# A change to a kernel

A Trainium2 kernel in raw Bass. Each change is traced through the code before it is run; then its result is given, and at the end why.

## The inputs

From the reference program:

~~~python
D_MODEL = 1024
BATCH = 1
SEQ = 256
DEPTH = 2
D_MIX = D_MODEL
D_RG = D_MIX // 2
RG_BLOCKS = 8
RG_BLOCK_W = D_RG // RG_BLOCKS
CONV_W = 4
RG_C = 8.0
GLA_HEADS = 4
GLA_VD = D_MIX - D_RG
GLA_KD = GLA_VD // 2
GLA_DK = GLA_KD // GLA_HEADS
GLA_DV = GLA_VD // GLA_HEADS
GLA_RANK = 16
GLA_TAU = 16.0
GLA_CHUNK = 64
D_IN = 2 * D_RG + 2 * GLA_KD + 2 * GLA_VD + GLA_RANK
D_FF = 2816
N_EXPERTS = 8
TOP_K = 2
N_DENSE = (DEPTH + 1) // 2
N_MOE = DEPTH // 2
EPS = 1e-6
CHUNK = 64
Q_BLOCK = 128
MLA_HEADS = 8
Q_LORA = 384
KV_LORA = 256
QK_NOPE = 64
QK_ROPE = 32
V_HEAD = 64
ROPE_THETA = 10000.0
MLSTM_HEADS = 8
MLSTM_HEAD_DIM = 64
MLSTM_W = MLSTM_HEADS * MLSTM_HEAD_DIM
MLSTM_CONV = 4
FFN_CONV = 3
MLA_W = MLA_HEADS * V_HEAD
IN_SIZES = (Q_LORA, KV_LORA, QK_ROPE,
            MLSTM_W, MLSTM_W, MLSTM_W, MLSTM_W,
            MLSTM_HEADS, MLSTM_HEADS,
            D_MODEL, D_MODEL)
IN_COLS = sum(IN_SIZES)
_drawn_inputs = setup_inputs
def setup_inputs(seed=0):
    out = dict(first_inputs(seed))
    for name, value in second_inputs(seed + 1).items():
        if name != "x":
            out[name + "_2"] = value
    return out
def setup_inputs(seed=0):
    import zlib
    import numpy as np
    out = dict(_drawn_inputs(seed))
    spreads = {}
    factors = {'rg_conv_b': 4.186,
     'rg_ba': 8.0,
     'rg_bx': 8.0,
     'gla_bg': 3.702,
     'gla_norm_g': 3.716,
     'norm_mix_w_2': 8.0,
     'q_norm_w_2': 8.0,
     'kv_norm_w_2': 8.0,
     'mlstm_conv_b_2': 64.0,
     'mlstm_head_norm_w_2': 8.0,
     'norm_ffn_w_2': 5.994,
     'ffn_conv_b_2': 6.382,
     'final_norm_w_2': 8.128}
    for name, (base, spread) in spreads.items():
        noise = np.random.default_rng([zlib.crc32(name.encode()), seed]).standard_normal(out[name].shape)
        drawn = base * np.exp(spread * noise) if base else spread * noise
        out[name] = __import__('jax').numpy.asarray(drawn.astype(out[name].dtype))
    for name, factor in factors.items():
        out[name] = (out[name] * factor).astype(out[name].dtype)
    return out
~~~

## The kernel

This version passes the check below. Parts that the changes do not touch are left out, as marked.

~~~python
import itertools
from collections import Counter
from contextlib import ExitStack
import numpy as np
import concourse.bass as bass
from concourse import mybir
F32 = mybir.dt.float32
F32R = mybir.dt.float32r
I32 = mybir.dt.int32
U32 = mybir.dt.uint32
ALU = mybir.AluOpType
ACT = mybir.ActivationFunctionType
AX_X = mybir.AxisListType.X
P = 128
T = 256
TB = T // P
DM = 1024
KB = DM // P
EPS = 1e-6
DFF = 2816
EXPERTS = 8
CHUNK_COLS = 256
CHUNKS = DFF // CHUNK_COLS
MODS = 6 * KB
MOD_ENDS = (2 * KB, 4 * KB, 5 * KB, MODS)
RING = 6
# ... lines 27 to 32 stand in the diff
ADA_AT = [1, 2, 1, 2, 1, 2] + [1] * 15 + [0]
BIG_NEG = -1.0e30
ROPE_THETA = 10000.0
# ... lines 36 to 40 left out
C_ONES, C_IDENT, C_PAIR, C_GLA, C_CAUSAL, C_CHUNKMASK, C_SWAP, C_RESET, C_LT, C_INV, C_RANK = (
# ... lines 42 to 53 left out
first_in x_in c_psum route_ready htok_psum htok_sb ada_done ada_used ang atok_psum attT_psum attT_sb att_exp
att_max att_norm att_psum att_y b_ready c8_ready c_act conv1 conv2 conv_a conv_last conv_v cq_sb cq_sq
cqn cqstd cqsum_psum down_done em_row exps_sb flow_sb g_ready gated gates_sb gbc_ready gelu_done gelu_sb
gm_sb h_ready hm_ready k_sb kend_psum kend_sb kr_sb kt_sb lf_abs lf_exp m_rows mb_psum mod_psum mult_sb
norm_mul norm_sq norm_std norm_sum o_psum outT_psum out_sb params q_sb qkm_sb qr_sb rgchain_v rgchain_m
ri_psum rope_ready scores_psum silu_done sp_exp states_sb stored u_ready units_used up_done v_sb
# ... lines 60 to 66 stand in the diff
MOE_CHUNKS = -(-DFF // MOE_WIDE)
MOE_HI = 4
F0 = {"dense": 0, "conv0": FFN_FB, "conv1": 2 * FFN_FB}
def expert_units():
    full = MOE_CHUNKS - 1
    def ups(c):
        return [(w, c, part) for part in range(2 if c < full else 1) for w in ("w1", "w3")]
    def downs(c):
        return [("w2", c, part) for part in range(2 if c < full else 1)]
    units = ups(0)
    for c in range(1, MOE_CHUNKS):
        units += ups(c) + downs(c - 1)
    return units + downs(full)
EXPERT_UNITS = expert_units()
N_UNITS = len(EXPERT_UNITS)
# ... lines 82 to 91 left out
def constants():
# ... lines 93 to 103 left out
    half = r % 32
# ... lines 105 to 111 left out
    c[:, C_RANK:C_RANK + P] = np.arange(1, P + 1)
# ... lines 113 to 117 left out
def unit_plan():
    order = []
    for li in range(2):
# ... lines 121 to 123 left out
        if li == 0:
            order += [(w, 0, c) for c in range(CHUNKS) for w in ("w1", "w3", "w2")]
        else:
            order += [("moe", e, i) for e in range(EXPERTS) for i in range(N_UNITS)]
# ... lines 128 to 136 left out
    plan, earlier, split, holder, count, wide = {}, {}, {}, {}, [0] * RING, 0
    for pos, key in enumerate(order):
        mixing = key[0] in MIX
        if pos == 0 or mixing != (order[pos - 1][0] in MIX):
            slot = {"rgx": 1, "kr": key[1]}.get(key[0], MIX_RING)
        count[slot] += {"kr": 4, "if": 2, "uqn": 3, "uqr": 12, "ukv": 4}.get(key[0], 1)
        plan[key], earlier[key] = (slot, count[slot], pos), holder.get(slot)
        holder[slot] = key
        if key[0] in SPLIT:
            if key[0] in ("flow", "if"):
                split[key] = (len(split), None, 2)
            else:
                buffer = wide % 2
                split[key] = (len(split), holder.get(MIX_RING + buffer), buffer)
                holder[MIX_RING + buffer] = key
                wide += 1
        slot = (slot + 1) % (MIX_RING if mixing else RING)
    return order, plan, earlier, split
def two_blocks(nc, d, out):
    order, plan, earlier, split = unit_plan()
# ... lines 157 to 161 left out
    MOE0, MOE_SLOT = plan[("moe", 0, 0)][2], plan[("moe", 0, 0)][0]
    ctx = ExitStack()
    with ctx:
        def sb(name, shape, dt=F32):
            return ctx.enter_context(nc.sbuf_tensor(name, shape, dt))
        def sem(name):
            return ctx.enter_context(nc.semaphore(name))
        at = {}
        def sb_at(name, shape):
            at[name] = -(-nc.sbuf_base // 32) * 32
# ... lines 172 to 178 stand in the diff
        sel = sb("sel", [8, 12 * P])
        vcol = sb("vcol", [P, 8, P])
        gate_w = sb_at("gate_w", [P, 2, 2, 4, P])
        wg2 = sb("wg2", [16, 2, T])
        router = sb("router", [P, KB, EXPERTS])
        gate_b = sb("gate_b", [8, 2, 2])
        c_col = sb("c_col", [P, 2, KB])
        mod = sb("mod", [P, MODS])
        scale_a = sb("scale_a", [P, 2, KB])
        small = sb("small", [P, 256])
        rope_cos = sb("rope_cos", [P, T])
        rope_sin = sb("rope_sin", [P, T])
        route = sb("route", [1, 1], I32)
        gate_rows = sb_at("gate_rows", [8, len(GATE_ROWS), T])
        arena = sb_at("arena", [P, 14592])
        bank = [ctx.enter_context(nc.psum_tensor(f"bank{i}", [P, 512], F32)) for i in range(8)]
        def region(start, cols):
            return arena[:, start:start + cols]
        ones = const[:, C_ONES:C_ONES + P]
        ident = const[:, C_IDENT:C_IDENT + P]
# ... lines 199 to 201 left out
        ada_full = [sem(f"ada_full{i}") for i in range(ADA_SLOTS)]
# ... lines 203 to 210 left out
        def unit_width(key):
            return {"flow": 16, "if": 16, "kr": P}.get(key[0], P if key[0] == "cq" and key[2] else 256)
        def split_parts(key):
            n = KB // 2 * unit_width(key)
            return plan[key][0], mix_hi[split[key][2]], (slice(0, n), slice(n, 2 * n))
        def slot_view(key, kbs, width):
            sl = ring[:, plan[key][0], 0:kbs * width]
            return sl.rearrange("p (k f) -> p k f", k=kbs)
        def ffn_src(names3, li, c):
            w1, w3, w2 = names3
            cs = slice(c * CHUNK_COLS, (c + 1) * CHUNK_COLS)
            return (rows(w1)[:, :, cs], rows(w3)[:, :, cs], rows(w2[cs, :]))
# ... lines 223 to 239 left out
        def rounded(name, shape, place, col=0):
            return nc.alloc_sbuf_tensor_at(name, shape, F32R, offset=at[place] + 4 * col)
        h_hi = rounded("h_hi", [P, KB, T], "arena", 4352)
        h_low = rounded("h_low", [P, KB, T], "h")
        w_hi = [rounded(f"w_hi{i}", [P, SLOT], "arena", c)[:, :] for i, c in enumerate((7424, 9472, 11520, 0))]
        w_low = rounded("w_low", [P, RING, SLOT], "ring")
        mix_hi = [rounded(f"mix_hi{i}", [P, SLOT], "ring", (MIX_RING + i) * SLOT)[:, :] for i in range(2)]
        mix_hi.append(rounded("mix_hi_small", [P, KB * 16], "arena", 13824)[:, :])
        mix_h_hi = rounded("mix_h_hi", [P, KB, T], "ada_acc")
        hidden_hi = rounded("hidden_hi", [P, 2, T], "arena", 3584)
        hidden_low = rounded("hidden_low", [P, 2, T], "arena", 2560)
        even = rounded("down_hi_even", [P, DM], "arena", 13568)
        down_hi_ffn = (even, rounded("down_hi_ffn", [P, DM], "arena", 6400))
        down_hi_conv = (even, rounded("down_hi_conv", [P, DM], "gate_w"))
# ... lines 254 to 265 stand in the diff
        y_low = [rounded("y_low0", [P, 512], "gate_rows", DM), rounded("y_low1", [P, 512], "arena", 13824)]
        MD = {n: region(*v) for n, v in dict(
            hidden=(6144, 2048), act=(8192, 1024), gates_t=(9216, 256), gbc=(9472, 2048)).items()}
        SQUARES2, MEAN2, STD2 = region(8192, KB * T), region(2560, T), region(2816, T)
        hidden = region(2560, 512).rearrange("p (i t) -> p i t", i=2)
        def grow(name):
# ... lines 272 to 277 stand in the diff
        def param_loads():
            rows_in = PARAM_ROWS.rearrange("p (k f) -> p k f", k=8)
            first = [(c_rows[0:KB, :], d["c"][0].rearrange("(r f) -> r f", f=P)),
                     (c_rows[KB:2 * KB, :], d["c_2"][0].rearrange("(r f) -> r f", f=P)),
                     (const[:, 0:C_PAIR], d["const_table"][:, 0:C_PAIR])]
            loads = [(sel[:, :], d["const_sel"])]
            def pack(i, row, vec):
# ... lines 285 to 289 left out
                loads.append((rows_in[row:row + n // P, i, :], src))
# ... lines 291 to 306 left out
            later = [(const[:, C_PAIR:], d["const_table"][:, C_PAIR:]),
                     (rope_sin[:, :].bitcast(I32), d["positions_2"].to_broadcast([P, T]))]
            later.append((router[:, :, :], rows(d["router_w"][0])))
            for li in range(2):
                later.append((wg2[:, li, :], d["gla_wg2"][li]))
                for n in range(2):
                    later.append((gate_b[:, li, n:n + 1],
                                  d["mlstm_gate_b_2"][li, 8 * n:8 * n + 8].unsqueeze(1)))
            for li in range(2):
                for g, name in enumerate(("rg_wa", "rg_wx")):
                    for hh in range(2):
                        r = slice(64 * hh, 64 * hh + 64)
                        src = d[name][li].rearrange("(b two) d e -> two d b e", two=2)[hh]
                        later.append((gate_w[r, li, g, :, r], src))
# ... lines 321 to 326 left out
        def _(sp):
            def load(key, dst, src):
                if earlier[key] is not None:
                    sp.wait_ge(s["units_used"], plan[earlier[key]][2] + 1)
# ... lines 331 to 335 left out
            for key in loads_in_order:
# ... lines 337 to 350 left out
                if key == ("rgx", 0, 0):
                    sp.wait_ge(s["ada_used"], KB - ADA_SLOTS)
# ... lines 353 to 364 left out
                elif kind in ("w1", "w3", "w2", "u1", "u3", "u2"):
# ... lines 366 to 371 left out
                    load(key, slot_view(key, *((KB, 256) if w < 2 else (2, DM))), srcs[w])
                elif kind == "cq":
                    width = 256 if j == 0 else 128
                    load(key, slot_view(key, KB, width), win2[li][:, :, 256 * j:256 * j + width])
# ... lines 376 to 398 left out
                elif kind == "ukv":
                    dst = slot_view(key, 2, DM).rearrange("p k (w h f) -> p k w h f", w=2, h=8)
# ... lines 401 to 407 left out
            for tb in range(TB):
                sp.wait_ge(s["out_sb"], 2 * (tb + 1))
                sp.dma_start(out[0, tb * P:(tb + 1) * P, :], region(2560 + tb * DM, DM)).then_inc(s["stored"], 16)
            sp.wait_ge(s["stored"], 16 * TB)
        @block.gpsimd
        def _(pool):
# ... lines 414 to 422 stand in the diff
                pool.dma_start(ada_in[:, slot, :], w[kb * P:(kb + 1) * P, j * SLOT:(j + 1) * SLOT])\
                    .then_inc(ada_full[slot], 16)
        @block.tensor
        def _(pe):
# ... lines 427 to 436 left out
            def mm(out, lhsT, rhs, start=True, stop=True, inc=None, shared=False):
                ins = nc.tensor.matmul(out, lhsT, rhs, start=start, stop=stop, skip_group_check=shared)
                if inc is not None:
                    ins.then_inc(s[inc], 1)
                elif owed:
                    ins.then_inc(s["units_used"], owed.pop())
                return ins
            def arrive(key):
                slot, count, _ = plan[key]
                pe.wait_ge(slot_full[slot], 16 * count)
            def project(key, b, kbs, moving, blocks, width=256, col=0, per_kb=None, inc=None):
                arrive(key)
                w = slot_view(key, kbs, width)
                for i in range(blocks):
                    m = min(P, width - i * P)
# ... lines 452 to 457 left out
                owed.append(1)
            def split_views(key):
                slot, hi, _ = split_parts(key)
                width = unit_width(key)
                return [w[:, 0:KB * width].rearrange("p (k f) -> p k f", k=KB) for w in (hi, w_low[:, slot, :])]
            def project_first(*units):
                def each(body):
                    for n, (key, b, blocks) in enumerate(units):
                        hi, low = split_views(key)
                        for i in range(blocks):
                            c = slice(i * P, min((i + 1) * P, unit_width(key)))
# ... lines 469 to 487 left out
            def project_split(key, b, blocks, cols=P, parts=None):
                hi, low = split_views(key)
# ... lines 490 to 501 left out
            def tokens_split(key, outs):
                hi, low = split_views(key)
# ... lines 504 to 909 left out
            def up_split(chunk, slots, fb2, b, first=False):
                cols = slice(fb2 * P, (fb2 + 1) * P)
                his = [w_hi[(2 * chunk + w) % 4].rearrange("p (k f) -> p k f", k=KB) for w in range(2)]
                def high(w):
# ... lines 914 to 932 left out
            def down_split(slot, fb2, n, w_hi2, first, last):
                low = w_low[:, slot, :].rearrange("p (k f) -> p k f", k=2)
                for k in range(KB):
                    cols = slice(k * P, (k + 1) * P)
# ... lines 937 to 941 left out
            def ffn(kind, li, f0, beside=None):
                for b in range(8):
                    fill(b, readers=b // 4)
                for f in range(FFN_FB + 1):
                    if f < FFN_FB:
# ... lines 947 to 953 left out
                        if fb2 == 1:
                            owed.append(2)
                    if f >= 1:
# ... lines 957 to 962 left out
                        if fb2 == 1:
                            owed.append(1)
            def moe_route():
# ... lines 966 to 968 left out
                for kb in range(KB):
                    need("h_ready")
                    for tb in range(TB):
# ... lines 972 to 975 left out
                for tb in range(TB):
# ... lines 977 to 983 left out
                upto = const[:, C_CAUSAL:C_CAUSAL + P]
# ... lines 985 to 988 left out
                mm(bank[1][:, 16:24], ones, m0, stop=False)
                mm(bank[1][:, 16:24], ones, m1, start=False, inc="routing_psum")
# ... lines 991 to 1009 stand in the diff
                    ins = nc.tensor.transpose(bank[1][0:8, tb * P:(tb + 1) * P], small[:, 64 + tb * 8:72 + tb * 8],
                                              ident)
                ins.then_inc(s["routing_psum"], 1)
                need("gates_sb")
                for e in range(EXPERTS):
                    mm(bank[2 + e // 2][:, (e % 2) * T:(e % 2 + 1) * T], sel[:, e * P:(e + 1) * P],
                       MD["gates_t"][0:8, :], inc="dn_psum" if e % 2 else None)
# ... lines 1017 to 1030 stand in the diff
                    if 0 in pairs:
                        pe.wait_ge(s["moe_spread_t"], e + 1)
                        pe.wait_ge(s["moe_y_low"], e + 1)
# ... lines 1034 to 1041 left out
                def turn(q):
                    blocks = chunk_blocks(q % MOE_CHUNKS)
                    pe.wait_ge(s["moe_hid"], q + 1)
# ... lines 1045 to 1047 left out
                    ins.then_inc(s["moe_turned"], 1)
                def up_unit(n, e, w, c, part):
                    q = e * MOE_CHUNKS + c
                    out = bank[2 * (q % 2) + (w == "w3")]
                    slot = (MOE_SLOT + n) % RING
                    width = chunk_blocks(c) * P
                    kbs = SLOT // width
                    hi = moe_w_hi[n % MOE_HI].rearrange("p (k f) -> p k f", k=kbs)
                    low = w_low[:, slot, :].rearrange("p (k f) -> p k f", k=kbs)
                    if w == "w1" and part == 0 and q >= 2:
                        pe.wait_ge(s["moe_ht_lo"], q - 1)
# ... lines 1059 to 1070 stand in the diff
                    slot = (MOE_SLOT + n) % RING
                    hi = moe_w_hi[n % MOE_HI].rearrange("p (k f) -> p k f", k=2)
                    low = w_low[:, slot, :].rearrange("p (k f) -> p k f", k=2)
                    first, last = c == 0, c == MOE_CHUNKS - 1
                    if part == 0:
                        pe.wait_ge(s["moe_ht_lo"], q + 1)
# ... lines 1077 to 1079 left out
                    for i in range(2):
                        cols = slice((2 * part + i) * P, (2 * part + i + 1) * P)
                        for half in range(2):
                            f = slice(half * 512, (half + 1) * 512)
                            mm(bank[4 + half][:, :], ht_hi[q % 2][:, cols], hi[:, i, f],
                               start=(first and part == 0 and i == 0), stop=False)
                            mm(bank[4 + half][:, :], ht_low[q % 2][:, cols], hi[:, i, f], start=False, stop=False)
                    pe.wait_ge(s["moe_lo"], n + 1)
                    for i in range(2):
                        cols = slice((2 * part + i) * P, (2 * part + i + 1) * P)
                        for half in range(2):
                            f = slice(half * 512, (half + 1) * 512)
# ... lines 1092 to 1098 stand in the diff
                        if w == "w2":
                            down_unit(n, e, c, part)
                            if part == 0 and c < MOE_CHUNKS - 1:
                                turn(q + 1)
                        else:
                            up_unit(n, e, w, c, part)
                            if c == 1 and part == 0 and w == "w3":
                                turn(q - 1)
                            if c == 0 and w == "w3" and e >= 1:
# ... lines 1108 to 1115 stand in the diff
                pe.wait_ge(s["ada_done"], 5)
                modulation(0, 0, 2 * KB)
            def moe_dense():
                PAIR_BLOCKS = 2 * FFN_FB
                pe.sem_inc(s["dn_down"], 1)
                def unit(pair, i, u):
                    n = i * N_UNITS + u
                    slot, count, _ = plan[("moe", i, u)]
                    pe.wait_ge(slot_full[slot], pair * (2 * N_UNITS // RING * 16) + count * 16)
                    return (MOE_SLOT + n) % RING
                def dense_up(pair, i, c, units):
                    wide = chunk_blocks(c) * P == MOE_WIDE
                    for j in range(chunk_blocks(c)):
                        idx = i * FFN_FB + c * 4 + j
                        pe.wait_ge(s["moe_hid"], pair * PAIR_BLOCKS + (idx + 1))
                        for w in range(2):
                            for kb in range(KB):
# ... lines 1133 to 1136 left out
                                wv = ring[:, (MOE_SLOT + i * N_UNITS + u) % RING, :].rearrange("p (k f) -> p k f", k=kbs)
# ... lines 1138 to 1140 left out
                    owed.append(len(units))
                def dense_down(pair, i, c, units, first, last):
                    for j in range(chunk_blocks(c)):
# ... lines 1144 to 1147 left out
                        pe.wait_ge(s["moe_hid"], pair * PAIR_BLOCKS + (idx + 5))
                        wv = ring[:, (MOE_SLOT + i * N_UNITS + u) % RING, :].rearrange("p (k f) -> p k f", k=2)
# ... lines 1150 to 1154 left out
                    owed.append(len(units))
                where = {}
                for u, (w, c, part) in enumerate(EXPERT_UNITS):
                    where.setdefault((w == "w2", c), []).append(u)
                def expert(pair, i, first=False, last=False):
                    dense_up(pair, i, 0, where[(False, 0)])
                    for c in range(1, MOE_CHUNKS):
# ... lines 1162 to 1164 left out
                    if i:
                        pe.wait_ge(s["dn_down"], pair * PAIR_BLOCKS + (PAIR_BLOCKS + 1))
                        while owed:
                            pe.sem_inc(s["units_used"], owed.pop())
# ... lines 1169 to 1235 left out
        def _(act):
# ... lines 1237 to 1251 left out
            def func(out, in_, f, **kw):
                return nc.scalar.activation(out, in_, f, **kw)
# ... lines 1254 to 1267 left out
            def used(key):
                act.wait_ge(s["units_used"], plan[key][2] + 1)
            def high(key):
                slot, hi, halves = split_parts(key)
                there = split[key][1]
                act.wait_ge(slot_full[slot], 16 * plan[key][1])
                for half, cols in enumerate(halves):
# ... lines 1275 to 1278 left out
                    func(hi[:, cols], ring[:, slot, cols], ACT.Copy).then_inc(s["split_hi"], 1)
# ... lines 1280 to 1284 left out
            def split_high(kind, li, chunk):
                if chunk < CHUNKS:
                    for w in range(2):
                        slot, count, _ = plan[(kind + "13"[w], li, chunk)]
                        act.wait_ge(slot_full[slot], 16 * count)
                        func(w_hi[(2 * chunk + w) % 4], ring[:, slot, :], ACT.Copy).then_inc(s["split_hi"], 1)
            def down_rows_high(kind, li, f, f0):
                slot, count, _ = plan[(kind + "2", li, f // 2)]
                if f % 2 == 0:
                    act.wait_ge(slot_full[slot], 16 * count)
                if f >= 2:
                    act.wait_ge(s["down_done"], f0 + f - 1)
                func((down_hi_ffn if kind == "w" else down_hi_conv)[f % 2][:, :],
                     ring[:, slot, (f % 2) * DM:(f % 2 + 1) * DM], ACT.Copy).then_inc(s["rows_hi"], 1)
            def hidden_high(f, f0):
                act.wait_ge(s["g_ready"], f0 + f + 1)
                func(hidden_hi[:, f % 2, :], hidden[:, f % 2, :], ACT.Copy).then_inc(s["down_hi"], 1)
# ... lines 1302 to 1555 left out
            def moe_high(n):
                slot, count, _ = plan[("moe", n // N_UNITS, n % N_UNITS)]
                act.wait_ge(slot_full[slot], 16 * count)
                if n >= MOE_HI:
                    act.wait_ge(s["units_used"], MOE0 + n - MOE_HI + 1)
                func(moe_w_hi[n % MOE_HI], ring[:, slot, :], ACT.Copy).then_inc(s["moe_hi"], 1)
            def moe_route():
                for n in range(2):
                    moe_high(n)
                for b in range(4):
                    need("htok_psum")
                    func(htok_hi[:, b // 2, (b % 2) * 512:(b % 2 + 1) * 512], bank[2 + b][:, :], ACT.Copy)\
# ... lines 1568 to 1572 left out
            def moe_dense():
                for j in range(4):
                    need("dn_psum")
                    func(MD["gbc"][:, j * 512:(j + 1) * 512], bank[2 + j][:, :], ACT.Copy)\
                        .then_inc(s["gbc_ready"], 1)
                for idx in range(EXPERTS * FFN_FB):
                    act.wait_ge(s["dn_psum"], 4 + idx + 1)
                    if idx >= 4:
                        act.wait_ge(s["moe_hid"], idx + 1)
                    i = idx % 4
                    func(MD["act"][:, i * T:(i + 1) * T], bank[(idx % (2 * FFN_FB)) % 4][:, 0:T], ACT.Silu)\
# ... lines 1584 to 1594 stand in the diff
                    func(spread_t[e % 2], bank[6][:, 0:T], ACT.Copy)\
                        .then_inc(s["moe_spread_t"], 1)
                def high_turned(q):
                    width = chunk_blocks(q % MOE_CHUNKS) * P
# ... lines 1599 to 1605 stand in the diff
                        q = e * MOE_CHUNKS + c
                        if n + 3 < EXPERTS * N_UNITS:
                            moe_high(n + 3)
                        if w == "w2":
                            if part == 0 and c < MOE_CHUNKS - 1:
                                high_turned(q + 1)
                            if c == MOE_CHUNKS - 1:
                                act.wait_ge(s["moe_spread_t"], e + 1)
                                act.wait_ge(s["units_used"], MOE0 + n + 1)
                                for half in range(2):
                                    func(y_hi[:, half * 512:(half + 1) * 512], bank[4 + half][:, :], ACT.Copy,
                                         scale=small[:, 140 + e:141 + e]).then_inc(s["moe_y"], 1)
                            continue
                        if w == "w3" and part == (c < MOE_CHUNKS - 1):
                            width = chunk_blocks(c) * P
                            act.wait_ge(s["units_used"], MOE0 + n + 1)
                            func(MS["hid"][:, 0:width], bank[2 * (q % 2)][:, 0:width], ACT.Silu)\
                                .then_inc(s["moe_silu"], 1)
                        if c == 1 and part == 0 and w == "w3":
# ... lines 1625 to 1632 stand in the diff
                    moe_gathered()
                with act.Else():
                    moe_dense()
# ... lines 1636 to 1665 left out
            high(("rgx", 1, 0))
            high(("rgx", 1, 1))
# ... lines 1668 to 1676 left out
            high(("kr", 1, 0))
            high(("cq", 1, 0))
# ... lines 1679 to 1684 left out
        def _(dve):
# ... lines 1686 to 1700 left out
            def tt(out, a, b, op):
                return nc.vector.tensor_tensor(out, a, b, op)
            def ts(out, a, s1, op0, s2=None, op1=None):
                if op1 is None:
                    return nc.vector.tensor_scalar(out, a, s1, None, op0)
                return nc.vector.tensor_scalar(out, a, s1, s2, op0, op1)
            def stt(out, a, sc, b, op0, op1):
# ... lines 1708 to 1715 stand in the diff
                else:
                    dve.wait_ge(s["ada_used"], n)
                    ins = stt(ada_acc[:, j, :], ada_in[:, slot, :], scalar, ada_acc[:, j, :], ALU.mult, ALU.add)
                ins.then_inc(s["ada_used"], 1)
            def ada_finish(layer, part=ADA_SLOTS):
                dve.wait_ge(s["ada_used"], layer * ADA_PER_LAYER + part * KB)
                dve.sem_inc(s["ada_done"], 1)
            late_pieces = (iter(range(KB, ADA_PER_LAYER)), iter(range(2 * ADA_PER_LAYER, 3 * ADA_PER_LAYER)))
# ... lines 1724 to 1726 left out
            def modulation(layer, c0, c1, b):
# ... lines 1728 to 1732 left out
                for part, name in enumerate(("norm_mix", "norm_ffn")):
                    scales = slice((3 * part + 1) * KB, (3 * part + 2) * KB)
                    if c0 <= scales.start and scales.stop <= c1:
                        settle(stt(scale_a[:, part, :], mod[:, scales], 1.0, v[:, pack[name]:pack[name] + KB],
                                   ALU.add, ALU.mult))
            def split_low(kind, li, chunk, units=(0, 1)):
                if chunk < CHUNKS:
                    for w in units:
                        need("split_hi")
                        slot = plan[(kind + "13"[w], li, chunk)][0]
                        tt(w_low[:, slot, :], ring[:, slot, :],
                           w_hi[(2 * chunk + w) % 4].bitcast(F32), ALU.subtract).then_inc(s["split_lo"], 1)
            def used(key):
                dve.wait_ge(s["units_used"], plan[key][2] + 1)
            def low(key):
                slot, hi, halves = split_parts(key)
                for cols in halves:
                    need("split_hi")
                    tt(w_low[:, slot, cols], ring[:, slot, cols], hi[:, cols].bitcast(F32), ALU.subtract)\
                        .then_inc(s["split_lo"], 1)
            def split_down(kind, li, f, f0):
                dve.wait_ge(s["down_hi"], f0 + f + 1)
                tt(hidden_low[:, f % 2, :], hidden[:, f % 2, :], hidden_hi[:, f % 2, :].bitcast(F32), ALU.subtract)\
                    .then_inc(s["down_lo"], 1)
            def down_rows_low(kind, li, f, f0):
                dve.wait_ge(s["rows_hi"], f0 + f + 1)
                slot = plan[(kind + "2", li, f // 2)][0]
                rows_of = slice((f % 2) * DM, (f % 2 + 1) * DM)
                hi = (down_hi_ffn if kind == "w" else down_hi_conv)[f % 2]
                tt(w_low[:, slot, rows_of], ring[:, slot, rows_of], hi[:, :].bitcast(F32), ALU.subtract)
            def split_h(norms, hi, c0):
                for kb in range(KB):
                    dve.wait_ge(s["h_ready"], norms * KB + kb + 1)
                    stt(h_low[:, kb, :], h[:, kb, :], mod[:, c0 + kb:c0 + kb + 1], hi[:, kb, :].bitcast(F32),
                        ALU.add, ALU.subtract).then_inc(s["h_lo"], 1)
# ... lines 1768 to 1791 left out
            def start():
# ... lines 1793 to 1812 left out
                dve.wait_ge(s["ada_used"], KB)
# ... lines 1814 to 2170 left out
            def ffn(f0, ada_layer):
                pieces = iter(range(ada_layer * ADA_PER_LAYER, (ada_layer + 1) * ADA_PER_LAYER))
# ... lines 2173 to 2189 left out
            def moe_route():
# ... lines 2191 to 2193 left out
                ltm = const[:, C_LT:C_LT + 64].rearrange("p (e j) -> p e j", e=8)
                for tb in range(TB):
# ... lines 2196 to 2205 left out
                    settle(ts(small[:, 96 + 8 * tb:104 + 8 * tb], small[:, 80:88], 1.5, ALU.is_lt))
                    settle(nc.vector.tensor_reduce(small[:, 88:89], l, AX_X, ALU.max))
                    settle(ts(small[:, 48 + 8 * tb:56 + 8 * tb], l, small[:, 88:89], ALU.subtract))
                dve.sem_inc(s["logits_sb"], 1)
                need("htok_sb", 4)
                for b in range(4):
                    cols = slice((b % 2) * 512, (b % 2 + 1) * 512)
                    ins = tt(htok_low[:, b // 2, cols], bank[2 + b][:, :], htok_hi[:, b // 2, cols].bitcast(F32),
                             ALU.subtract)
                ins.then_inc(s["htok_sb"], 1)
                need("routing_psum")
# ... lines 2217 to 2222 stand in the diff
                settle(tt(small[:, 64:80], small[:, 96:112], small[:, 48:64], ALU.mult))
                settle(nc.vector.tensor_reduce(small[:, 88:90], small[:, 64:80].rearrange("p (b e) -> p b e", b=2),
                                               AX_X, ALU.add))
                settle(nc.vector.reciprocal(small[:, 90:92], small[:, 88:90]))
                for tb in range(TB):
                    g = small[:, 64 + 8 * tb:72 + 8 * tb]
                    ins = ts(g, g, small[:, 90 + tb:91 + tb], ALU.mult)
                tell(ins, "gates_sb")
            def pick(e):
                if e >= 2:
# ... lines 2233 to 2241 stand in the diff
                    moe_gathered()
# ... lines 2243 to 2255 stand in the diff
                    tt(w_low[:, slot, :], ring[:, slot, :], moe_w_hi[n % MOE_HI].bitcast(F32), ALU.subtract)\
                        .then_inc(s["moe_lo"], 1)
                def low_turned(q):
                    width = chunk_blocks(q % MOE_CHUNKS) * P
                    dve.wait_ge(s["moe_ht_hi"], q + 1)
                    tt(ht_low[q % 2][:, 0:width], bank[2 * (q % 2)][:, 0:width],
                       ht_hi[q % 2][:, 0:width].bitcast(F32), ALU.subtract).then_inc(s["moe_ht_lo"], 1)
                def add(e, pairs):
                    for j in pairs:
# ... lines 2265 to 2268 left out
                        ins.then_inc(s["moe_added"], 1)
                        if e == EXPERTS - 1:
                            dve.wait_ge(s["moe_added"], 4 * e + j + 1)
# ... lines 2272 to 2278 stand in the diff
                        n = e * N_UNITS + i
                        q = e * MOE_CHUNKS + c
                        if n + 2 < EXPERTS * N_UNITS:
                            low(n + 2)
                        if w == "w2":
                            if part == 0 and c < MOE_CHUNKS - 1:
                                low_turned(q + 1)
                            if c == MOE_CHUNKS - 1:
                                for half in range(2):
                                    dve.wait_ge(s["moe_y"], 2 * e + half + 1)
                                    high = y_hi[:, half * 512:(half + 1) * 512].bitcast(F32)
                                    ins = stt(y_low[half][:, :], bank[4 + half][:, :], small[:, 140 + e:141 + e],
                                              high, ALU.mult, ALU.subtract)
                                ins.then_inc(s["moe_y_low"], 1)
                            if part == 1 and c in (0, 3):
                                ada_piece(next(pieces))
                            continue
                        if w == "w3" and part == (c < MOE_CHUNKS - 1):
                            width = chunk_blocks(c) * P
                            dve.wait_ge(s["moe_silu"], q + 1)
                            tt(MS["hid"][:, 0:width], MS["hid"][:, 0:width], bank[2 * (q % 2) + 1][:, 0:width],
                               ALU.mult).then_inc(s["moe_hid"], 1)
                        if c == 1 and part == 0 and w == "w3":
# ... lines 2302 to 2311 stand in the diff
                need("routing_psum")
                nc.vector.tensor_copy(MD["gates_t"][0:8, :], bank[1][0:8, 0:T]).then_inc(s["gates_sb"], 1)
                need("gbc_ready", 4)
                dve.sem_inc(s["moe_hid"], 4)
                pieces = iter(range(2 * ADA_PER_LAYER + KB, 3 * ADA_PER_LAYER))
                done = [0]
                for e in range(EXPERTS):
                    for n in itertools.islice(pieces, 2):
                        ada_piece(n)
                    for c in range(MOE_CHUNKS):
                        for j in range(chunk_blocks(c)):
# ... lines 2323 to 2330 left out
                            tt(MD["hidden"][:, i * T:(i + 1) * T], act_j,
                               bank[(idx % (2 * FFN_FB)) % 4][:, T:2 * T], ALU.mult).then_inc(s["moe_hid"], 1)
                        done.append(done[-1] + chunk_blocks(c))
                ada_finish(2)
                dve.wait_ge(s["dn_down"], EXPERTS * FFN_FB + 1)
# ... lines 2336 to 2417 left out
~~~

## The check

Each version is built for the chip and then run in the instruction-level simulator with its race detector on. The run must end, and the outputs must be finite and agree with the reference within bounds. A version can fail by a data race, a semaphore race, a deadlock, NaN or inf, wrong values, a read of memory that it has not written, or a refusal by the build. The simulator fills memory that was never written with NaN and refuses most reads of bytes that still belong to an earlier tile.

## Change 1, to the kernel above

~~~diff
--- before.py
+++ after.py
@@ -27,6 +27,7 @@
 SLOT = 2048
 ADA_SLOTS = 3
 ADA_PER_LAYER = KB * ADA_SLOTS
+MOE_PIECES = range(2 * ADA_PER_LAYER + KB, 3 * ADA_PER_LAYER)
 MIX_RING = 4
 SPLIT = frozenset("rgx flow q k v gate g kr cq ckv if qm km vm gmla gml om".split())
 MIX = SPLIT | frozenset("wout uqn uqr ukv brmla brml wout2".split())
@@ -60,7 +61,7 @@
 vcol_ready w_arg w_exp wout_psum x_psum x_ready ycat_ready yla_sb yml_ready z_br
     zeroed headsq_sb headsum_psum outgate_sb scores_sb z_loggate
 heads_psum headstd_sb split_hi split_lo h_lo rot_psum rot_sb down_hi down_lo moe_hi moe_lo moe_silu
-moe_hid moe_turned moe_ht_hi moe_ht_lo moe_hx_psum moe_hx_hi moe_gather_in moe_prep moe_spread_t
+moe_hid moe_turned moe_ht_hi moe_ht_lo moe_hx_psum moe_hx_hi moe_hx_lo moe_picked moe_prep moe_spread_t
 moe_spread moe_added dn_down moe_y moe_y_low routing_psum logits_sb dn_psum z_up mla_sb half_used down_part rows_hi later_in norm_sq2 norm_sum2 norm_mean2
 """
 MOE_WIDE = 512
@@ -172,7 +173,7 @@
             return sb(name, shape)
         ring = sb_at("ring", [P, RING, SLOT])
         ada_acc = sb_at("ada_acc", [P, ADA_SLOTS, SLOT])
-        ada_in = sb("ada_in", [P, ADA_SLOTS, SLOT])
+        ada_in = sb_at("ada_in", [P, ADA_SLOTS, SLOT])
         x = sb("x", [P, KB, T])
         h = sb_at("h", [P, KB, T])
         const = sb("const", [P, C_COLS])
@@ -254,12 +255,15 @@
         MS = {n: region(*v) for n, v in dict(hid=(13312, 512)).items()}
         moe_w_hi = [rounded(f"moe_w_hi{i}", [P, SLOT], "arena", i * SLOT)[:, :] for i in range(3)]
         moe_w_hi.append(rounded("moe_w_hi3", [P, SLOT], "h")[:, :])
-        hx_hi = rounded("hx_hi", [P, KB, P], "arena", 6144)
-        hx_low = rounded("hx_low", [P, KB, P], "arena", 7168)
+        hx_hi = [rounded("hx_hi_even", [P, KB, P], "arena", 6144)]
+        hx_low = [rounded("hx_low_even", [P, KB, P], "arena", 7168)]
+        for i in (1, 2):
+            hx_hi.append(rounded(f"hx_hi_odd{i}", [P, KB, P], "ada_in", i * SLOT))
+            hx_low.append(rounded(f"hx_low_odd{i}", [P, KB, P], "ada_in", i * SLOT + DM))
         htok_hi = rounded("htok_hi", [P, TB, DM], "arena", 8192)
         htok_low = rounded("htok_low", [P, TB, DM], "arena", 10240)
         spread_t = [rounded(f"spread_t{i}", [P, T], "arena", 12288 + T * i)[:, :] for i in range(2)]
-        picks = [rounded(f"pick{i}", [P, TB, P], "arena", 12800 + T * i) for i in range(2)]
+        picks = rounded("picks", [P, 2, TB, P], "arena", 12800)
         ht_hi = [rounded(f"ht_hi{i}", [P, MOE_WIDE], "gate_w", 1024 * i) for i in range(2)]
         ht_low = [rounded(f"ht_low{i}", [P, MOE_WIDE], "gate_w", 1024 * i + 512) for i in range(2)]
         y_hi = rounded("y_hi", [P, DM], "gate_rows")
@@ -272,6 +276,15 @@
             return gate_rows[:, GATE_ROWS.index(name), :]
         c_rows = region(4608, P)
         X_TOKENS, PARAM_ROWS = region(7168, TB * DM), region(6144, 8 * P)
+        def hx_place(e):
+            return 1 + e // 2 % 2 if e % 2 else 0
+        ada_slot, ada_count, ada_earlier, ada_holder = [], [], [], {}
+        for n in range(4 * ADA_PER_LAYER):
+            i = 0 if n in MOE_PIECES else n % ADA_SLOTS
+            ada_slot.append(i)
+            ada_earlier.append(ada_holder.get(i))
+            ada_count.append(ada_slot.count(i))
+            ada_holder[i] = n
         def ada_place(n):
             layer, m = divmod(n, ADA_PER_LAYER)
             return layer, m % KB, ((0, 1, 2) if layer < 2 else (1, 2, 0))[m // KB]
@@ -414,9 +427,11 @@
             nc.gpsimd.memset(gate_w[:, :, :, :, :], 0.0).then_inc(s["zeroed"], 1)
             for n in range(4 * ADA_PER_LAYER):
                 layer, kb, j = ada_place(n)
-                slot = n % ADA_SLOTS
-                if n >= ADA_SLOTS:
-                    pool.wait_ge(s["ada_used"], n - ADA_SLOTS + 1)
+                slot = ada_slot[n]
+                if ada_earlier[n] is not None:
+                    pool.wait_ge(s["ada_used"], ada_earlier[n] + 1)
+                if slot and n in range(MOE_PIECES.stop, MOE_PIECES.stop + ADA_SLOTS):
+                    pool.wait_ge(s["units_used"], MOE0 + EXPERTS * N_UNITS)
                 if n == KB:
                     pool.wait_ge(slot_full[plan[("rgx", 0, 1)][0]], 16)
                 w = d["ada_w" if layer < 2 else "ada_w_2"][layer % 2]
@@ -991,19 +1006,22 @@
                 need("htok_sb", 5)
                 for b in range(8):
                     fill(b, readers=0)
-                gather(0)
+                gather(0, 0, 6)
+                gather(0, 1, 4)
                 need("route_ready")
-            def gather(e):
-                pe.wait_ge(s["moe_gather_in"], 2 * e + 1)
+            def gather(e, half, b0):
+                pe.wait_ge(s["moe_picked"], e + 2)
                 if e:
                     pe.wait_ge(s["moe_spread_t"], e)
-                for kb in range(KB):
-                    out = bank[6 + kb // 4][:, (kb % 4) * P:(kb % 4 + 1) * P]
+                    if half:
+                        pe.wait_ge(s["moe_hx_lo"], 4 * e + 4)
+                for k in range(4):
+                    out = bank[b0 + k // 2][:, (k % 2) * T:(k % 2 + 1) * T].rearrange("p (x q) -> p x q", x=2)
+                    cols = slice((4 * half + k) * P, (4 * half + k + 1) * P)
                     for tb in range(TB):
-                        cols = slice(kb * P, (kb + 1) * P)
-                        mm(out, htok_hi[:, tb, cols], picks[e % 2][:, tb, :], start=(tb == 0), stop=False)
-                        mm(out, htok_low[:, tb, cols], picks[e % 2][:, tb, :], start=False, stop=(tb == 1),
-                           inc="moe_hx_psum" if kb == KB - 1 and tb else None)
+                        mm(out, htok_hi[:, tb, cols], picks[:, :, tb, :], start=(tb == 0), stop=False)
+                        mm(out, htok_low[:, tb, cols], picks[:, :, tb, :], start=False, stop=(tb == 1),
+                           inc="moe_hx_psum" if k == 3 and tb else None)
             def dense_gates():
                 need("gates_sb")
                 for tb in range(TB):
@@ -1017,14 +1035,13 @@
                 need("gbc_ready", 4)
             def moe_gathered():
                 def prepare(e):
-                    pe.wait_ge(s["moe_gather_in"], 2 * e + 2)
                     if e:
                         pe.wait_ge(s["moe_added"], 4 * e)
                     for tb in range(TB):
-                        nc.tensor.transpose(bank[6][:, tb * P:(tb + 1) * P], picks[e % 2][:, tb, :].bitcast(F32),
+                        nc.tensor.transpose(bank[6][:, tb * P:(tb + 1) * P], picks[:, e % 2, tb, :].bitcast(F32),
                                             ident)
                     for tb in range(TB):
-                        mm(bank[6][:, 2 * P:2 * P + 1], picks[e % 2][:, tb, :].bitcast(F32),
+                        mm(bank[6][:, 2 * P:2 * P + 1], picks[:, e % 2, tb, :].bitcast(F32),
                            small[:, 64 + 8 * tb + e:65 + 8 * tb + e],
                            start=(tb == 0), stop=(tb == 1), inc="moe_prep" if tb else None)
                 def spread(e, pairs):
@@ -1059,12 +1076,12 @@
                     pe.wait_ge(s["moe_hi"], n + 1)
                     for i in range(kbs):
                         kb = part * kbs + i
-                        mm(out[:, 0:width], hx_hi[:, kb, :], hi[:, i, :], start=(kb == 0), stop=False)
-                        mm(out[:, 0:width], hx_low[:, kb, :], hi[:, i, :], start=False, stop=False)
+                        mm(out[:, 0:width], hx_hi[hx_place(e)][:, kb, :], hi[:, i, :], start=(kb == 0), stop=False)
+                        mm(out[:, 0:width], hx_low[hx_place(e)][:, kb, :], hi[:, i, :], start=False, stop=False)
                     pe.wait_ge(s["moe_lo"], n + 1)
                     for i in range(kbs):
                         kb = part * kbs + i
-                        mm(out[:, 0:width], hx_hi[:, kb, :], low[:, i, :], start=False, stop=(kb == KB - 1),
+                        mm(out[:, 0:width], hx_hi[hx_place(e)][:, kb, :], low[:, i, :], start=False, stop=(kb == KB - 1),
                            inc="units_used" if i == kbs - 1 else None)
                 def down_unit(n, e, c, part):
                     q = e * MOE_CHUNKS + c
@@ -1092,7 +1109,7 @@
                             mm(bank[4 + half][:, :], ht_hi[q % 2][:, cols], low[:, i, f], start=False,
                                stop=(last and i == 1), inc="units_used" if i and half else None)
                 for e in range(EXPERTS):
-                    pe.wait_ge(s["moe_gather_in"], 2 * e + 2)
+                    pe.wait_ge(s["moe_hx_lo"], 4 if e == 0 else 8 * (e // 2 + 1))
                     for i, (w, c, part) in enumerate(EXPERT_UNITS):
                         n = e * N_UNITS + i
                         q = e * MOE_CHUNKS + c
@@ -1108,8 +1125,11 @@
                                 spread(e - 1, (0, 1) if part == 0 else (2, 3))
                             if c == 3 and w == "w3" and part == 1:
                                 prepare(e)
-                            if c == MOE_CHUNKS - 1 and w == "w3" and e + 1 < EXPERTS:
-                                gather(e + 1)
+                            if e % 2 and e + 1 < EXPERTS and w == "w3":
+                                if c == 4 and part == 1:
+                                    gather(e + 1, 0, 6)
+                                if c == MOE_CHUNKS - 1:
+                                    gather(e + 1, 1, 6)
                 next_modulation()
                 spread(EXPERTS - 1, range(4))
             def next_modulation():
@@ -1584,11 +1604,14 @@
                         .then_inc(s["moe_silu"], 1)
                 act.sem_inc(s["moe_hi"], EXPERTS * N_UNITS - 3)
             def moe_gathered():
-                def gathered(e):
-                    act.wait_ge(s["moe_hx_psum"], e + 1)
-                    for half in range(2):
-                        func(hx_hi[:, 4 * half:4 * half + 4, :].rearrange("p k q -> p (k q)"),
-                             bank[6 + half][:, :], ACT.Copy).then_inc(s["moe_hx_hi"], 1)
+                def gathered(e, half, b0, which=(0, 1)):
+                    act.wait_ge(s["moe_hx_psum"], e + half + 1)
+                    for i in which:
+                        for b in range(2):
+                            kb = 4 * half + 2 * b
+                            rows_of = bank[b0 + b][:, :].rearrange("p (k x q) -> p k x q", k=2, x=2)[:, :, i, :]
+                            func(hx_hi[hx_place(e + i)][:, kb:kb + 2, :], rows_of, ACT.Copy)\
+                                .then_inc(s["moe_hx_hi"], 1)
                 def prepared(e):
                     act.wait_ge(s["moe_prep"], e + 1)
                     func(small[:, 140 + e:141 + e], bank[6][:, 2 * P:2 * P + 1], ACT.Copy)
@@ -1599,7 +1622,10 @@
                     act.wait_ge(s["moe_turned"], q + 1)
                     func(ht_hi[q % 2][:, 0:width], bank[2 * (q % 2)][:, 0:width], ACT.Copy)\
                         .then_inc(s["moe_ht_hi"], 1)
-                gathered(0)
+                act.wait_ge(s["ada_used"], MOE_PIECES.start)
+                for i in range(2):
+                    gathered(0, 0, 6, (i,))
+                    gathered(0, 1, 4, (i,))
                 for e in range(EXPERTS):
                     for i, (w, c, part) in enumerate(EXPERT_UNITS):
                         n = e * N_UNITS + i
@@ -1625,8 +1651,11 @@
                             high_turned(q - 1)
                         if c == 3 and w == "w3" and part == 1:
                             prepared(e)
-                        if c == MOE_CHUNKS - 1 and w == "w3" and e + 1 < EXPERTS:
-                            gathered(e + 1)
+                        if e % 2 and e + 1 < EXPERTS and w == "w3":
+                            if c == 4 and part == 1:
+                                gathered(e + 1, 0, 6)
+                            if c == MOE_CHUNKS - 1:
+                                gathered(e + 1, 1, 6)
             def moe():
                 most = act.value_load(route[0:1, 0:1])
                 with act.If(most < P + 1):
@@ -1708,8 +1737,8 @@
                 return nc.vector.scalar_tensor_tensor(out, a, sc, b, op0, op1)
             def ada_piece(n):
                 layer, kb, j = ada_place(n)
-                slot = n % ADA_SLOTS
-                dve.wait_ge(ada_full[slot], 16 * (n // ADA_SLOTS + 1))
+                slot = ada_slot[n]
+                dve.wait_ge(ada_full[slot], 16 * ada_count[n])
                 scalar = c_col[:, layer // 2, kb:kb + 1]
                 if kb == 0:
                     ins = ts(ada_acc[:, j, :], ada_in[:, slot, :], scalar, ALU.mult)
@@ -2217,6 +2246,7 @@
                 settle(nc.vector.tensor_copy(small[:, 112:136], bank[1][:, 0:24]))
                 dve.sem_inc(bank_free[1], 1)
                 pick(0)
+                pick(1)
                 settle(nc.vector.tensor_reduce(small[:, 92:93], small[:, 128:136], AX_X, ALU.max))
                 tell(nc.vector.tensor_copy(route[0:1, 0:1], small[0:1, 92:93]), "route_ready")
                 need("sp_exp")
@@ -2233,9 +2263,9 @@
                     dve.wait_ge(s["moe_prep"], e - 1)
                 for tb in range(TB):
                     k = tb * 8 + e
-                    ins = ts(picks[e % 2][:, tb, :], const[:, C_RANK:C_RANK + P], small[:, 112 + k:113 + k],
+                    ins = ts(picks[:, e % 2, tb, :], const[:, C_RANK:C_RANK + P], small[:, 112 + k:113 + k],
                              ALU.is_equal, small[:, 96 + k:97 + k], ALU.mult)
-                ins.then_inc(s["moe_gather_in"], 1)
+                ins.then_inc(s["moe_picked"], 1)
             def moe():
                 most = dve.value_load(route[0:1, 0:1])
                 with dve.If(most < P + 1):
@@ -2243,13 +2273,17 @@
                 with dve.Else():
                     moe_dense()
             def moe_gathered():
-                def gathered(e):
-                    for half in range(2):
-                        dve.wait_ge(s["moe_hx_hi"], 2 * e + half + 1)
-                        high = hx_hi[:, 4 * half:4 * half + 4, :].rearrange("p k q -> p (k q)")
-                        ins = tt(hx_low[:, 4 * half:4 * half + 4, :].rearrange("p k q -> p (k q)"),
-                                 bank[6 + half][:, :], high.bitcast(F32), ALU.subtract)
-                    ins.then_inc(s["moe_gather_in"], 1)
+                hx_done = [0]
+                def gathered(e, half, b0, which=(0, 1)):
+                    for i in which:
+                        for b in range(2):
+                            hx_done[0] += 1
+                            dve.wait_ge(s["moe_hx_hi"], hx_done[0])
+                            kb = slice(4 * half + 2 * b, 4 * half + 2 * b + 2)
+                            rows_of = bank[b0 + b][:, :].rearrange("p (k x q) -> p k x q", k=2, x=2)[:, :, i, :]
+                            tt(hx_low[hx_place(e + i)][:, kb, :], rows_of,
+                               hx_hi[hx_place(e + i)][:, kb, :].bitcast(F32), ALU.subtract)\
+                                .then_inc(s["moe_hx_lo"], 1)
                 def low(n):
                     slot = (MOE_SLOT + n) % RING
                     dve.wait_ge(s["moe_hi"], n + 1)
@@ -2272,7 +2306,9 @@
                             dve.sem_inc(s["x_ready"], 2)
                 low(0)
                 low(1)
-                gathered(0)
+                for i in range(2):
+                    gathered(0, 0, 6, (i,))
+                    gathered(0, 1, 4, (i,))
                 pieces = late_pieces[1]
                 for e in range(EXPERTS):
                     for i, (w, c, part) in enumerate(EXPERT_UNITS):
@@ -2302,10 +2338,15 @@
                             low_turned(q - 1)
                         if c == 0 and w == "w3" and e >= 1:
                             add(e - 1, (0, 1) if part == 0 else (2, 3))
-                        if c == 2 and w == "w3" and part == 1 and e + 1 < EXPERTS:
-                            pick(e + 1)
-                        if c == MOE_CHUNKS - 1 and w == "w3" and e + 1 < EXPERTS:
-                            gathered(e + 1)
+                        if e % 2 and e + 1 < EXPERTS and w == "w3":
+                            if c == 2 and part == 1:
+                                pick(e + 1)
+                            if c == 4 and part == 0:
+                                pick(e + 2)
+                            if c == 4 and part == 1:
+                                gathered(e + 1, 0, 6)
+                            if c == MOE_CHUNKS - 1:
+                                gathered(e + 1, 1, 6)
                 ada_finish(2)
                 add(EXPERTS - 1, range(4))
             def moe_dense():
~~~

### Trace

1. The hunks, in order.
- `MOE_PIECES` = range(56, 72), from `ADA_PER_LAYER` = 24.
- `moe_gather_in` is replaced by `moe_picked` and `moe_hx_lo`.
- `ada_in` becomes `sb_at`.
- `hx_hi`/`hx_low` become three places: arena 6144/7168, and `ada_in` slots 1 and 2. `picks` becomes one [P,2,TB,P] tensor at 12800.
- `hx_place` and the `ada_slot`/`ada_count`/`ada_earlier` tables are added.
- Pool: table slots, and a new `units_used` wait.
- PE `gather(e, half, b0)`: two experts at once, banks 6,7 and 4,5.
- `prepare` loses its `moe_gather_in` wait.
- `up_unit` reads `hx[hx_place(e)]`; the expert loop waits on `moe_hx_lo`; gathers run at odd e, c=4 and c=5.
- ACT `gathered`, plus an `ada_used` wait.
- DVE: `ada_piece` tables, `pick(1)` added, `pick` increments `moe_picked`, new `gathered`, new schedule.

2. Constants. `MOE_CHUNKS` = 6; `N_UNITS` = 4 + 4·6 + (2+2) + 1 = 33; the loop's 2·33//6 = 11 agrees. `hx_place` for e = 0..7 gives 0,1,0,2,0,1,0,2. Each odd place is 1024 + 1024 columns, exactly one `SLOT`. `picks` spans 12800..13311, and `hid` starts at 13312. The matmul output is [P,2,128], 256 fp32 columns inside one bank. Each k finishes its group before the next `start`, so clearing the bank's bits loses no partial sum.

3. Ada tables. Pieces 56..71 use slot 0. Slot 1 is last held by 55, slot 2 by 53, slot 0 by 54. ACT's `wait_ge(ada_used, 56)` therefore covers every read of slots 1 and 2. Can it be met at that point? `late_pieces[1]` starts at 48; the gathered loop takes 2 per expert, 16 in all, and the dense path starts at 56, so 48..55 are consumed before. Pieces 73 and 74 wait for `units_used` ≥ MOE0 + 264, after the last `up_unit`; 72 goes to slot 0 after piece 71. `ada_count` matches one +16 per DMA per slot. DVE's `hx_low` writes follow `moe_hx_hi`, hence ACT's wait.

4. Counts. `moe_picked`: picks 0,1 give 2; `gather(0)` waits 2. At e=1, `pick(2)`, `pick(3)` give 4, and `gather(2)` waits e+2 = 4; `gather(6)` waits 8, the total. `moe_hx_psum`: 1,2 for e=0; 3,4 for e=2; ACT waits e+half+1, matching. `moe_hx_lo`: 8 after the first pair, with the first four being i=0, so expert 0 waits 4 and expert 1 waits 8. `gather(2,1)` waits 4·2+4 = 12, the end of half 0; expert 2 waits 16; `gather(6,1)` waits 28; experts 6, 7 wait 32, the total.

5. Overwrite of `picks`. `pick(2)` waits `moe_prep` ≥ 1, `prepare(0)`, and writes slot 0. `pick(3)` at e=1, c=4, part 0 waits `moe_prep` ≥ 2, given by `prepare(1)` at c=3; `prepare(1)` needs `moe_added` ≥ 4 from DVE at c=0, earlier. No cycle forms. `prepare(e)` reads picks that the earlier `moe_picked` wait covered, so its removed wait is replaced. At e=1, c=4, part 1, `gather(2,0)` waits `moe_spread_t` ≥ 2 from `prepared(1)` at c=3, which also frees bank 6; bank 7's `add` readers are covered by `prepare`'s `moe_added` wait. In `prepared`, the `small` copy carries no increment, as before the change.

6. Place 0 is overwritten by ACT `gathered(2,0)` during expert 1, which reads place 1; i=1 writes place 2, last read by nobody, later by expert 3 before expert 5's gather. Readers are earlier matmuls on PE, and the Trainium skill, "TensorE: Matmul & The Clock Gate", states matmuls complete in program order, so `moe_hx_psum` covers them. At e=3, `gathered(4)` writes place 0 and `hx_place(5)` = 1 while expert 3 reads place 2. No overlap arises.

7. Banks 4,5 after the first gather. DVE reads them for i=1 up to `moe_hx_lo` = 8, but expert 0 waits only 4. The first `down_unit` (c=0) writes them after `wait_ge(moe_ht_lo, q + 1)`. `low_turned(0)` sits after all four `gathered` calls on DVE's queue. Its increment is on a later DVE instruction on a FIFO queue, many instructions later, each `tt` having waited on ACT's copy. This closes for hardware; whether the detector credits same-engine order is outside what the Trainium skill says. Bank 6 is next written at `prepare(0)`, later still, and bank 7 at `spread(0, (0, 1))` after that. Before the gather, bank 4,5 readers (`htok`) are covered by `need("htok_sb", 5)`.

8. ACT against DVE in the same bank. Before the change ACT read bank 6, then bank 7, once each, and DVE read each bank after its copy. Now each bank is read twice by each engine. In the loop, `gathered(2, 0, 6)` on ACT runs: copy 9 bank 6 (i=0), copy 10 bank 7 (i=0), copy 11 bank 6 (i=1), copy 12 bank 7 (i=1). DVE: `wait_ge(moe_hx_hi, 9)` then reads bank 6, i=0. ACT's copy 11 reads bank 6 with no wait on `moe_hx_lo` or anything from DVE; the only wait in ACT's `gathered` is `moe_hx_psum`. Is the pair ordered? DVE's read follows copy 9 only, and copy 11 follows nothing on DVE. It is unordered. The same holds for bank 7, DVE's read 10 against copy 12.

9. The first gather has it too: ACT copies 1..4 read banks 6,7,4,5 (i=0), copies 5..8 the same banks (i=1). DVE's first `tt` on bank 6 waits for `moe_hx_hi` ≥ 1, and copy 5 on bank 6 waits for `moe_hx_psum` ≥ 1, already met. The columns are disjoint (x=0 against x=1) on all 128 partitions. The Trainium skill, "PSUM — Partial Sum Buffer", states that two engines on one bank and quadrant at once collide, ScalarE read against VectorE read included, even at disjoint columns. In the loop the overlap is likely in time: DVE's 256-column `tt` starts after copy 9 and runs about as long as copy 10, which copy 11 follows directly.

10. Does the path run? It needs `most < P + 1`: 512 assignments over 8 experts average 64, so no expert above 128 is the likely case. The routing depends on data not printed.

11. Operands. ACT and DVE read PSUM with strided views, one PSUM input per `tt`. The moving operand `picks[:, :, tb, :]` is a 3-D F32R view written under the name `picks` by `pick` before the wait. The aliases `hx_*_odd` are written under their own names before `up_unit` reads them; afterwards `ada_in` slots 1, 2 are rewritten by DMA before `ada_piece` reads. `sb_at` only records where the tensor starts and adds no bytes.

12. Weighing. Counts, slots and aliasing close, with no deadlock or wrong index found. The open fault is the unordered ACT and DVE reads of one PSUM bank in steps 8 and 9, first met at the initial `gathered` calls, and unordered on every schedule. Whether the detector reports read against read is not stated by the printed lines, and the looping order of the change looks arranged to space the reads in time only. The forecast is a bank conflict reported as a data race, with a pass as the main alternative if read pairs go unreported.

Verdict before the run: it fails with a data race (chance of passing: 42 in 100).

### Result

The version failed with a data race.

~~~text
PsumBankConflict: PSUM bank conflict (core 0): Activation READ(bank6) and the earlier DVE READ(bank6) both use PSUM bank 6, partitions 0-31, and nothing orders them: the earlier instruction is DVE instruction #465 and engine Activation is only synchronized with DVE instructions through #457.
Prior Instruction I-23252 : DVE TensorTensor wait:S[moe_hx_hi]>=1 out=[dt.float32r@hx_low_even_70_set:[[1024, 128], [1, 256]]] in=[dt.float32@bank6_set:[[512, 128], [256, 2], [1, 128]], dt.float32@hx_hi_even_69_set:[[1024, 128], [1, 256]]] op=AluOpType.subtract  update:S[moe_hx_lo]++1
Current Instruction I-19094 : ACT Activation wait:S[moe_hx_psum]>=1 out=[dt.float32r@hx_hi_odd1_71_set:[[1024, 128], [1, 256]]] in=[dt.float32@bank6_set+128:[[512, 128], [256, 2], [1, 128]], 0, 1, 0] func=ActivationFunctionType.Copy  update:S[moe_hx_hi]++1
~~~

## Trying a fix

Step 9 found this fault: the DVE subtraction waiting `moe_hx_hi` >= 1 reads bank 6 while ACT's fifth copy, into `hx_hi_odd1`, waits only `moe_hx_psum` >= 1. Each i=1 copy needs a `moe_hx_lo` wait, in the loop too, as step 8 says.

~~~diff
--- before.py
+++ after.py
@@ -1605,8 +1605,12 @@
                 act.sem_inc(s["moe_hi"], EXPERTS * N_UNITS - 3)
             def moe_gathered():
+                hx_done = [0]
                 def gathered(e, half, b0, which=(0, 1)):
                     act.wait_ge(s["moe_hx_psum"], e + half + 1)
                     for i in which:
                         for b in range(2):
+                            hx_done[0] += 1
+                            if i:
+                                act.wait_ge(s["moe_hx_lo"], hx_done[0] - 4 // len(which))
                             kb = 4 * half + 2 * b
                             rows_of = bank[b0 + b][:, :].rearrange("p (k x q) -> p k x q", k=2, x=2)[:, :, i, :]
~~~

Initial copies 5 to 8 wait for `moe_hx_lo` 1 to 4. In the loop the distance is two: copies 11 and 12 wait for 9 and 10, copies 15 and 16 for 13 and 14. Those DVE reads need only i=0 copies already issued, so no cycle appears. The remaining risk is another bank or alias conflict that the first message hid, above all the reuse of banks 4 to 7 or of `ada_in`; a pass is more likely. Chance of passing: 77 in 100.

The patched version passed the check.

The run confirms that with the `moe_hx_lo` waits the change passes; it was not run on a chip. The patch cures the fault: each i=1 copy waits for VectorE's i=0 read of the same bank. It gives up the overlap of those two, and keeps the paired gathers and all three places. The waits at the opening calls and in the loop were not tested apart. No other printed place needs mending.

## Why change 1 failed

The deciding rule comes from the Trainium skill, "PSUM — Partial Sum Buffer": two engines on one bank and quadrant at once collide, read against read and disjoint columns included. By that page, reads that overlap in time on a chip raise the collision error and return wrong data in part, near the edge of the overlap even without the error (not run). Before the change ScalarE read each bank once per gather, and VectorE's wait followed that one copy.

The trace in hindsight. The forecast was right, and step 9 decided it. The result settles step 12's doubt: read against read is reported. Step 10's guess that the gathered path runs is confirmed. Step 8's conflict inside the loop was not reached by the failing run; the patched version orders it by the same wait. Step 7 left same-engine order open. The message counts VectorE's instructions "through #457", which is order along one queue, and the patched version, whose reads of banks 4 and 5 rest on such order, passed. Step 3 inferred that pieces 48..55 are consumed earlier; the lines that do so are left out.

To carry over. When a change packs two results into one PSUM bank that ScalarE and VectorE both read on the same 32-partition quadrant, list every read of each bank per engine and check that each pair across the engines is ordered. For example, the semaphore that releases the second engine may sit on the first engine's last read of that bank or on a completion ordered after it, or the first engine may wait for the second before it reads the bank again. Disjoint columns and read-only access do not exempt the pair.
